# A change to a kernel

A Trainium2 kernel in raw Bass for eight cores. Each change is traced through the code before it is run; then its result is given, and at the end why.

## The inputs

From the reference program:

~~~python
D_MODEL = 1024
BATCH = 4
SEQ = 4096
DEPTH = 1
CHUNK = 64
N_META = 16
Q_BLOCK = 128
D_CONV = 512
CONV_WIDTH = 31
N_HEADS = 8
QK_NOPE = 64
QK_ROPE = 32
V_HEAD = 64
D_ATTN = N_HEADS * V_HEAD
Q_LORA = 384
KV_LORA = 256
ROPE_THETA = 10000.0
D_MIX = D_CONV + D_ATTN
D_IN = 2 * D_CONV + Q_LORA + KV_LORA + QK_ROPE
D_FF = 2816
FFN_CONV_WIDTH = 3
EPS = 1e-6
NEG = -1e30
def setup_inputs(seed: int = 0) -> dict:
    key = jax.random.key(seed)
    ks = jax.random.split(key, 24)
    f32 = jnp.float32
    def nrm(k, shape, scale):
        return jax.random.normal(k, shape, f32) * scale
    def gain(k, shape):
        return 1.0 + 0.02 * jax.random.normal(k, shape, f32)
    L = DEPTH
    return {
        'x': jax.random.normal(ks[0], (BATCH, SEQ, D_MODEL), f32),
        'meta_tokens': nrm(ks[1], (N_META, D_MODEL), 1.0),
        'mix_norm_g': gain(ks[2], (L, D_MODEL)),
        'w_in': nrm(ks[3], (L, D_MODEL, D_IN), D_MODEL ** -0.5),
        'q_norm_g': gain(ks[4], (L, Q_LORA)),
        'w_uq': nrm(ks[5], (L, Q_LORA, N_HEADS * (QK_NOPE + QK_ROPE)), Q_LORA ** -0.5),
        'kv_norm_g': gain(ks[6], (L, KV_LORA)),
        'w_ukv': nrm(ks[7], (L, KV_LORA, N_HEADS * (QK_NOPE + V_HEAD)), KV_LORA ** -0.5),
        'conv_w': nrm(ks[8], (L, CONV_WIDTH, D_CONV), CONV_WIDTH ** -0.5),
        'conv_b': nrm(ks[9], (L, D_CONV), 0.02),
        'conv_ln_g': gain(ks[10], (L, D_CONV)),
        'conv_ln_b': nrm(ks[11], (L, D_CONV), 0.02),
        'conv_out_g': gain(ks[12], (L, D_CONV)),
        'attn_out_g': gain(ks[13], (L, D_ATTN)),
        'w_out': nrm(ks[14], (L, D_MIX, D_MODEL), D_MIX ** -0.5),
        'ffn_norm_g': gain(ks[15], (L, D_MODEL)),
        'w_ffn_up': nrm(ks[16], (L, D_MODEL, 2 * D_FF), D_MODEL ** -0.5),
        'ffn_conv_w': nrm(ks[17], (L, FFN_CONV_WIDTH, 2 * D_FF), FFN_CONV_WIDTH ** -0.5),
        'ffn_conv_b': nrm(ks[18], (L, 2 * D_FF), 0.02),
        'w_ffn_down': nrm(ks[19], (L, D_FF, D_MODEL), D_FF ** -0.5),
        'final_norm_g': gain(ks[20], (D_MODEL,)),
    }
~~~

## The kernel

This version passes the check below. Parts that the changes do not touch are left out, as marked.

~~~python
import numpy as np
import ml_dtypes
from contextlib import ExitStack
import concourse.bass as bass
import concourse.mybir as mybir
from concourse.bass_utils import run_bass_kernel_spmd
F32 = mybir.dt.float32
BF = mybir.dt.bfloat16
AF = mybir.ActivationFunctionType
ALU = mybir.AluOpType
D = 1024
NWIN = 2080
HALO = 32
NOWN = 2048
NPRE = 2048
NMETA = 16
NK = NPRE + NMETA + NOWN
KOWN = NPRE + NMETA
EPS = 1e-6
SCALE = 96 ** -0.5
NEGM = -30000.0
UPAD = 30
V_GOUT = 0
V_CW = 8
V_CB = V_CW + 124
V_LG = V_CB + 4
V_LB = V_LG + 4
V_FW = V_LB + 4
V_FB = V_FW + 132
NV = V_FB + 44
FFN_MACROS = [[(32, 510), (542, 173)], [(715, 510), (1225, 173)], [(1398, 510), (1908, 172)]]
class Arena:
    def __init__(self, nc, lo=16512, hi=229344):
        self.nc = nc
        self.lo = lo
        self.hi = hi
        self.n = 0
    def _size(self, shape, dt):
        n = 1
        for x in shape[1:]:
            n *= x
        b = n * (2 if dt == BF else 4)
        return (b + 31) // 32 * 32
    def up(self, name, shape, dt=F32):
        sz = self._size(shape, dt)
        off = self.lo
        self.lo += sz
        assert self.lo <= self.hi, ("SBUF overflow", name, self.lo, self.hi)
        self.n += 1
        return self.nc.alloc_sbuf_tensor_at("%s_%d" % (name, self.n), list(shape), dt, offset=off)
    def down(self, name, shape, dt=F32):
        sz = self._size(shape, dt)
        self.hi -= sz
        assert self.lo <= self.hi, ("SBUF overflow", name, self.lo, self.hi)
        self.n += 1
        return self.nc.alloc_sbuf_tensor_at("%s_%d" % (name, self.n), list(shape), dt, offset=self.hi)
def blocks_of(n, bs=128):
    return [(r, min(bs, n - r)) for r in range(0, n, bs)]
def build():
    nc = bass.Bass("TRN2", target_bir_lowering=False)
    es = ExitStack()
    def dram(name, shape, dt=F32, out=False):
        return nc.dram_tensor(name, list(shape), dt, kind="ExternalOutput" if out else "ExternalInput")
    xw_d = dram("xw", [NWIN, D])
    xp_d = dram("xp", [NPRE, D])
    meta_d = dram("meta", [NMETA, D])
    csk_d = dram("csk", [128, 33, 32])
    csq_d = dram("csq", [128, 17, 32])
# ... lines 69 to 72 left out
    vecs_d = dram("vecs", [128, NV])
    gin_d = dram("gin", [128, D])
    gq_d = dram("gq", [128, 384])
    gkv_d = dram("gkv", [128, 256])
    gffn_d = dram("gffn", [128, D])
    gfin_d = dram("gfin", [128, D])
    win_d = dram("win", [128, 8, 1696])
# ... lines 80 to 86 left out
    A = Arena(nc)
    ident = A.up("ident", [128, 128], BF)
    onesm = A.up("onesm", [128, 128], BF)
    onecol = A.up("onecol", [128, 1], BF)
    onesf = A.up("onesf", [128, 64], F32)
    vecs = A.up("vecs", [128, NV])
    swT = A.up("swT", [128, 4, NWIN], BF)
    stat1 = A.up("stat1", [128, 34 * 3])
    statu = A.up("statu", [128, 50 * 3])
    statc = A.up("statc", [128, 18 * 6])
    statf = A.up("statf", [128, 18 * 3])
    statd = A.up("statd", [128, 18 * 3])
    ps = es.enter_context(nc.psum_tensor("ps", [128, 8, 512], F32))
    psb = ps.bitcast(BF)
    mark_persist = A.lo
    ckvnT = A.up("ckvnT", [128, 2, NK], BF)
    krotT = A.up("krotT", [32, NK], BF)
    cqnT = A.up("cqnT", [128, 3, NWIN], BF)
    wuq = A.up("wuq", [128, 3, 768], BF)
    wk = A.up("wk", [128, 2, 512], BF)
    wv = A.up("wv", [128, 2, 512], BF)
    mark_lat = A.lo
    diag = A.up("diag", [128, 4, 31, 128], BF)
    uT = A.up("uT", [128, 4, UPAD + NWIN], BF)
    mark1 = A.lo
    win = A.up("win", [128, 8, 1696], BF)
    gin = A.up("gin", [128, D])
    gq = A.up("gq", [128, 384])
    gkv = A.up("gkv", [128, 256])
    csk = A.up("csk", [128, 33, 32])
    csq = A.up("csq", [128, 17, 32])
    xts = [A.up("xt%d" % i, [128, D]) for i in range(3)]
    junk = A.up("junk", [128, D], BF)
    junku = A.up("junku", [128, 384], BF)
    nbs = [A.up("nb%d" % i, [128, D], BF) for i in range(2)]
    nTs = [A.up("nT%d" % i, [128, 8, 512], BF) for i in range(3)]
# ... lines 123 to 127 left out
    A.lo = mark1
# ... lines 129 to 133 left out
    A.lo = mark_lat
    wout = A.down("wout", [128, 8, D], BF)
    oT = A.down("oT", [128, 4, NWIN], BF)
    QT = A.up("QT", [128, 8, NWIN], BF)
# ... lines 138 to 146 left out
    A.lo = mark_persist
# ... lines 148 to 161 left out
    def sem(name):
        return es.enter_context(nc.semaphore(name))
    B1 = []
    for g in range(4):
        for bi, (r0, nb) in enumerate(blocks_of(512)):
# ... lines 167 to 170 left out
        for bi, (r0, nb) in enumerate(blocks_of(512)):
            B1.append((xw_d, HALO + g * 512 + r0, nb, r0, 6 + g, KOWN + g * 512 + r0, HALO + g * 512 + r0,
                       17 + g * 4 + bi, 1 + g * 4 + bi))
    NB1 = len(B1)
# ... lines 175 to 183 left out
    NU1 = len(U1)
    kv_order = [n for n, u in enumerate(U1) if u[1] == "kv"]
    q_order = [n for n, u in enumerate(U1) if u[1] == "q"]
    def units_of(b):
        return [n for n in (kv_at.get(b), q_at.get(b)) if n is not None]
    group_last = {}
    for b, blk in enumerate(B1):
        group_last[blk[4]] = b
    GL = []
    for g in range(5, 10):
        wcol = 0 if g == 5 else HALO + (g - 6) * 512
        ntok = HALO if g == 5 else 512
        for i in range(4):
            GL.append((g, i, wcol, ntok, group_last[g] + 5 + i))
    STEPS1 = max(NB1 + 9, GL[-1][4] + 2)
    s_ident = sem("ident_loaded")
    s_vecs = sem("vecs_loaded")
    s_mem = sem("pool_memsets")
    s_win = sem("win_loaded")
    s_w3 = sem("proj_weights_loaded")
    s_gains = sem("gains_loaded")
    s_x = [sem("x_loaded%d" % i) for i in range(3)]
    s_upad = sem("upad_zeroed")
    s_diag = sem("diag_built")
    s_xsq = sem("x_squared")
    s_xrt = sem("x_root")
    s_xrc = sem("x_rstd")
    s_nb = sem("x_normed")
    s_ptr = sem("x_transposed")
    s_nT = sem("nT_copied")
    s_plat = sem("lat_product")
    s_usq = sem("lat_squared")
    s_urt = sem("lat_root")
    s_urc = sem("lat_rstd")
    s_rope = sem("krot_parts")
    s_lat = sem("lat_normed")
    s_pltr = sem("lat_transposed")
    s_latT = sem("latT_copied")
    s_pglu = sem("glu_product")
    s_sig = sem("glu_sigmoid")
    s_glu = sem("glu_done")
    END1 = [(s_nT, NB1), (s_latT, NU1), (s_lat, NU1), (s_glu, 20), (s_diag, 124), (s_pltr, NU1), (s_pglu, 20), (s_nb, NB1)]
    C2 = [(0, HALO)] + [(HALO + g * 512, 512) for g in range(4)]
    s_pcv = sem("conv_product")
    s_y = sem("conv_biased")
    s_ybf = sem("conv_bf16")
    s_ysq = sem("conv_squared")
    s_pmean = sem("ln_mean")
    s_psq = sem("ln_meansq")
    s_mean = sem("ln_mean_copied")
    s_m2a = sem("ln_mean_squared")
# ... lines 235 to 258 left out
    def add_keys(h):
        for (c0, n) in key_tiles:
            U3.append(("K", h, c0, n))
# ... lines 262 to 296 left out
    NG, NE = len(gidx), len(eidx)
# ... lines 298 to 307 left out
    BL, UP, DN = [], [], []
# ... lines 309 to 320 left out
    NBL = [len(bl) for bl in BL]
# ... lines 322 to 345 left out
    s_pdn = sem("down_product")
    s_dadd = sem("down_added")
    s_dsq = sem("down_squared")
    s_drt = sem("down_root")
    s_drc = sem("down_rstd")
    s_dout = sem("down_out")
    s_out = sem("out_stored")
    NOUT = blo[3]
    def sp_program(e):
        e.dma_start(ident[:], ident_d.ap()).then_inc(s_ident, 16)
        e.dma_start(vecs[:], vecs_d.ap()).then_inc(s_vecs, 16)
        e.dma_start(gin[:], gin_d.ap()).then_inc(s_gains, 16)
        e.dma_start(gq[:], gq_d.ap()).then_inc(s_gains, 16)
        e.dma_start(gkv[:], gkv_d.ap()).then_inc(s_gains, 16)
        e.dma_start(csk[:], csk_d.ap()).then_inc(s_gains, 16)
        e.dma_start(csq[:], csq_d.ap()).then_inc(s_gains, 16)
        for b, (src, row, nb, r0, g, kcol, wcol, ck, cq) in enumerate(B1):
            if b >= 3:
                e.wait_ge(s_nb, b - 2)
            e.dma_start(xts[b % 3][:nb], src.ap()[row:row + nb, :]).then_inc(s_x[b % 3], 16)
        for (s, v) in END1 + END2:
            e.wait_ge(s, v)
        e.dma_start(csq3[:], csq4_d.ap()).then_inc(s_csq3, 16)
        for h in range(8):
            e.dma_start(QT[96:105, h, :], maskq_d.ap()).then_inc(s_msk, 16)
        for i in range(2):
            e.dma_start(KTs[i][96:105, :], maskk_d.ap()).then_inc(s_msk, 16)
            e.dma_start(KTs[i][64:96, :], krotT[:, :]).then_inc(s_msk, 16)
        for n in range(16):
            if n >= 2:
                e.wait_ge(s_wout, n - 1)
            kc, hf = n // 2, n % 2
            e.dma_start(wstage[n % 2][:], wout_d.ap()[:, kc, hf * 512:(hf + 1) * 512]).then_inc(s_wst[n % 2], 16)
        for (s, v) in END3:
            e.wait_ge(s, v)
        e.dma_start(gfin[:], gfin_d.ap()).then_inc(s_gains5, 16)
        e.dma_start(gffn[:], gffn_d.ap()).then_inc(s_gains5, 16)
        for mi in range(3):
            for k, (_, s, tok0, nb, col, hs) in enumerate(BL[mi]):
                n = blo[mi] + k
                if n >= 2:
                    e.wait_ge(s_h, 4 * (n - 1))
                e.dma_start(xt5[n % 2][:nb], xw_d.ap()[tok0:tok0 + nb, :]).then_inc(s_x5[n % 2], 16)
            for k, (_, s, tok0, nb, col, hs) in enumerate(BL[mi]):
                n = blo[mi] + k
                lo = max(tok0, s)
                e.wait_ge(s_dout, n + 1)
                e.dma_start(out_d.ap()[lo - HALO:tok0 + nb - HALO, :], outs[lo - tok0:nb, :]).then_inc(s_out, 16)
        e.wait_ge(s_out, 16 * NOUT)
    def pool_program(e):
        e.memset(onesm[:], 1.0 / 512.0).then_inc(s_mem, 1)
        e.memset(onecol[:], 1.0).then_inc(s_mem, 1)
        e.memset(onesf[:], 1.0).then_inc(s_mem, 1)
        for kc in range(8):
            e.dma_start(win[:, kc, :], win_d.ap()[:, kc, :], max_dma_last_dim=8192).then_inc(s_win, 16)
        for kc in range(3):
            e.dma_start(wuq[:, kc, :], wuq_d.ap()[:, kc, :], max_dma_last_dim=8192).then_inc(s_w3, 16)
        for kc in range(2):
            e.dma_start(wk[:, kc, :], wk_d.ap()[:, kc, :], max_dma_last_dim=8192).then_inc(s_w3, 16)
            e.dma_start(wv[:, kc, :], wv_d.ap()[:, kc, :], max_dma_last_dim=8192).then_inc(s_w3, 16)
        for (s, v) in END1 + END2:
            e.wait_ge(s, v)
        e.memset(rden[:], 0.0).then_inc(s_mem3, 1)
        e.memset(Vt[:, :, :, 64:65], 1.0).then_inc(s_mem3, 1)
        for (s, v) in END3:
            e.wait_ge(s, v)
        e.memset(actT[:], 0.0).then_inc(s_actz, 1)
        for mi in range(3):
            for k, (_, s, tok0, nb, col, hs) in enumerate(BL[mi]):
                n = blo[mi] + k
                if n >= 1:
                    e.wait_ge(s_pst, 2 * n)
                e.tensor_tensor(sqs[0][:, :, 0:nb], swT[:, :, tok0:tok0 + nb], swT[:, :, tok0:tok0 + nb], ALU.mult).then_inc(s_sq5, 1)
                e.tensor_tensor(sqs[1][:, :, 0:nb], oT[:, :, tok0:tok0 + nb], oT[:, :, tok0:tok0 + nb], ALU.mult).then_inc(s_sq5, 1)
            for j in range(22):
                w = mi * 22 + j
                if w >= 2:
                    e.wait_ge(s_pup, 2 * (w - 1))
                e.dma_start(wups[w % 2][:], wup_d.ap()[j], max_dma_last_dim=8192).then_inc(s_wup[w % 2], 16)
                if mi == 0:
                    e.dma_start(wdn[:, j, :], wdn_d.ap()[:, j, :], max_dma_last_dim=8192).then_inc(s_wdn, 16)
    def pe_stage1(e):
        e.wait_ge(s_ident, 16)
        glu_at = {gl[4]: m for m, gl in enumerate(GL)}
        for t in range(STEPS1):
            b = t - 7
            if 0 <= b < NB1:
                nb = B1[b][2]
                for n in units_of(b):
                    _, kind, k = U1[n]
                    tb = 2 + n % 2
                    e.wait_ge(s_lat, n + 1)
                    if n >= 2:
                        e.wait_ge(s_latT, n - 1)
                    if kind == "kv":
                        e.transpose(psb[:, tb, 0:nb], latkv[k % 2][:nb, 0:128], ident[:nb, :nb])
                        e.transpose(psb[:, tb, 128:128 + nb], latkv[k % 2][:nb, 128:256], ident[:nb, :nb])
                        e.transpose(psb[0:32, tb, 256:256 + nb], krot_sb[k % 2][:nb, 0:32], ident[:nb, :nb]).then_inc(s_pltr, 1)
                    else:
                        e.transpose(psb[:, tb, 0:nb], latq[k % 2][:nb, 0:128], ident[:nb, :nb])
                        e.transpose(psb[:, tb, 128:128 + nb], latq[k % 2][:nb, 128:256], ident[:nb, :nb])
                        e.transpose(psb[:, tb, 256:256 + nb], latq[k % 2][:nb, 256:384], ident[:nb, :nb]).then_inc(s_pltr, 1)
            if t in glu_at:
                m = glu_at[t]
                g, i, wcol, ntok, _ = GL[m]
                nT = nTs[g % 3]
                e.wait_ge(s_nT, group_last[g] + 1)
                if m >= 1:
                    e.wait_ge(s_glu, m)
                for kc in range(8):
                    e.matmul(ps[:, 6, 0:ntok], win[:, kc, i * 128:(i + 1) * 128], nT[:, kc, 0:ntok], start=(kc == 0), stop=(kc == 7))
                for kc in range(8):
                    mm = e.matmul(ps[:, 7, 0:ntok], win[:, kc, 512 + i * 128:512 + (i + 1) * 128], nT[:, kc, 0:ntok], start=(kc == 0), stop=(kc == 7))
                mm.then_inc(s_pglu, 1)
            b = t - 5
            if 0 <= b < NB1:
                nb, r0, g = B1[b][2], B1[b][3], B1[b][4]
                nT = nTs[g % 3]
                if b == 0:
                    e.wait_ge(s_win, 128)
                e.wait_ge(s_nT, b + 1)
                for n in units_of(b):
                    _, kind, k = U1[n]
                    bank = 4 + n % 2
                    if n >= 2:
                        e.wait_ge(s_lat, n - 1)
                    lo, w = (1408, 288) if kind == "kv" else (1024, 384)
                    for kc in range(8):
                        mm = e.matmul(ps[:nb, bank, 0:w], nT[:, kc, r0:r0 + nb], win[:, kc, lo:lo + w], start=(kc == 0), stop=(kc == 7))
                    mm.then_inc(s_plat, 1)
            b = t - 3
            if 0 <= b < NB1:
                nb = B1[b][2]
                e.wait_ge(s_nb, b + 1)
                if b >= 2:
                    e.wait_ge(s_nT, b - 1)
                for kc in range(8):
                    mm = e.transpose(psb[:, b % 2, kc * 128:kc * 128 + nb], nbs[b % 2][:nb, kc * 128:(kc + 1) * 128], ident[:nb, :nb])
                mm.then_inc(s_ptr, 1)
    def pe_stage2(e):
        for (s, v) in END1:
            e.wait_ge(s, v)
        e.wait_ge(s_mem, 3)
        for ti, (c0, n) in enumerate(C2):
            for i in range(4):
                k = ti * 4 + i
# ... lines 492 to 648 left out
        for k, (_, s, tok0, nb, col, hs) in enumerate(bl):
# ... lines 650 to 659 left out
    def pe_program(e):
        pe_stage1(e)
        pe_stage2(e)
        pe_stage3a(e)
        pe_stage3b(e)
        for mi in range(3):
            pe_stage5(e, mi)
    def act_stage1(e):
        glu_at = {gl[4] + 1: m for m, gl in enumerate(GL)}
        for t in range(STEPS1):
            b = t - 8
            if 0 <= b < NB1:
                nb, kcol, wcol = B1[b][2], B1[b][5], B1[b][6]
                for n in units_of(b):
                    tb = 2 + n % 2
                    e.wait_ge(s_pltr, n + 1)
                    if U1[n][1] == "kv":
                        src = psb[:, tb, 0:256].rearrange("p (k t) -> p k t", k=2)[:, :, 0:nb]
                        e.activation(ckvnT[:, :, kcol:kcol + nb], src, AF.Copy)
                        e.activation(krotT[0:32, kcol:kcol + nb], psb[0:32, tb, 256:256 + nb], AF.Copy).then_inc(s_latT, 1)
                    else:
                        src = psb[:, tb, 0:384].rearrange("p (k t) -> p k t", k=3)[:, :, 0:nb]
                        e.activation(cqnT[:, :, wcol:wcol + nb], src, AF.Copy).then_inc(s_latT, 1)
            if t in glu_at:
                m = glu_at[t]
                ntok = GL[m][3]
                e.wait_ge(s_pglu, m + 1)
                if m >= 2:
                    e.wait_ge(s_glu, m - 1)
                e.activation(sig_sb[m % 2][:, 0:ntok], ps[:, 7, 0:ntok], AF.Sigmoid).then_inc(s_sig, 1)
            b = t - 6
            if 0 <= b < NB1:
                nb = B1[b][2]
                for n in units_of(b):
                    w = 256 if U1[n][1] == "kv" else 384
                    e.wait_ge(s_plat, n + 1)
                    e.activation(junku[:nb, 0:w], ps[:nb, 4 + n % 2, 0:w], AF.Square, accum_out=statu[:nb, 3 * n + 0:3 * n + 1]).then_inc(s_usq, 1)
                    e.wait_ge(s_usq, n + 1)
                    e.activation(statu[:nb, 3 * n + 1:3 * n + 2], statu[:nb, 3 * n + 0:3 * n + 1], AF.Sqrt, bias=EPS, scale=1.0 / w).then_inc(s_urt, 1)
            b = t - 4
            if 0 <= b < NB1:
                nb, r0, g = B1[b][2], B1[b][3], B1[b][4]
                e.wait_ge(s_ptr, b + 1)
                if g >= 3 and r0 == 0:
                    e.wait_ge(s_plat, units_of(group_last[g - 3])[-1] + 1)
                    if g - 3 >= 5:
                        e.wait_ge(s_pglu, 4 * (g - 3 - 5) + 4)
                src = psb[:, b % 2, :].rearrange("p (k t) -> p k t", k=8)[:, :, 0:nb]
                e.activation(nTs[g % 3][:, :, r0:r0 + nb], src, AF.Copy).then_inc(s_nT, 1)
            b = t - 2
            if 0 <= b < NB1:
                nb = B1[b][2]
                e.wait_ge(s_xsq, b + 1)
                e.activation(stat1[:nb, 3 * b + 1:3 * b + 2], stat1[:nb, 3 * b + 0:3 * b + 1], AF.Sqrt, bias=EPS, scale=1.0 / D).then_inc(s_xrt, 1)
            b = t - 1
            if 0 <= b < NB1:
                nb = B1[b][2]
                e.wait_ge(s_x[b % 3], 16 * (b // 3 + 1))
                e.activation(junk[:nb], xts[b % 3][:nb], AF.Square, accum_out=stat1[:nb, 3 * b + 0:3 * b + 1]).then_inc(s_xsq, 1)
    def act_stage2(e):
        for (s, v) in END1:
            e.wait_ge(s, v)
        e.wait_ge(s_vecs, 16)
        for ti, (c0, n) in enumerate(C2):
            for i in range(4):
                k = ti * 4 + i
                e.wait_ge(s_pcv, k + 1)
                if ti >= 1:
                    e.wait_ge(s_t1, 4 * (ti - 1) + i + 1)
                    e.wait_ge(s_psq, ti)
                e.activation(y_sb[:, i, 0:n], ps[:, k % 4, 0:n], AF.Identity, bias=vecs[:, V_CB + i:V_CB + i + 1]).then_inc(s_y, 1)
                e.wait_ge(s_y, k + 1)
                e.activation(ysq[:, i, 0:n], y_sb[:, i, 0:n], AF.Square).then_inc(s_ysq, 1)
            e.wait_ge(s_pmean, ti + 1)
            if ti >= 1:
                e.wait_ge(s_t2, 4 * ti)
            e.activation(stat[:, 0, 0:n], ps[:, 4, 0:n], AF.Copy).then_inc(s_mean, 1)
            e.activation(stat[:, 1, 0:n], ps[:, 4, 0:n], AF.Square).then_inc(s_m2a, 1)
            e.wait_ge(s_var, 2 * ti + 2)
            e.activation(stat[:, 1, 0:n], stat[:, 1, 0:n], AF.Sqrt).then_inc(s_sq2, 1)
            for i in range(4):
                k = ti * 4 + i
                e.wait_ge(s_t2, k + 1)
                e.activation(swT[:, i, c0:c0 + n], tmp2[k % 2][:, 0:n], AF.Silu, bias=vecs[:, V_LB + i:V_LB + i + 1],
                             scale=vecs[:, V_LG + i:V_LG + i + 1]).then_inc(s_sw, 1)
    def act_stage3a(e):
        for (s, v) in END2:
            e.wait_ge(s, v)
        e.wait_ge(s_mem3, 2)
        for bi, (c0, nk) in enumerate(key_blocks):
            e.wait_ge(s_pv0, bi + 1)
            src = ps[:nk, 6 + bi % 2, :].rearrange("p (h d) -> p h d", h=8)
            e.activation(Vt[:nk, bi, :, 0:64], src, AF.Copy).then_inc(s_v, 1)
        for t in range(17 + 3):
            bi = t - 3
            if bi >= 0:
                c0, nb = win_blocks[bi]
                e.wait_ge(s_pqt, bi + 1)
                src = psb[0:96, 4 + bi % 2, :].rearrange("p (h t) -> p h t", h=8)[:, :, 0:nb]
                e.activation(QT[0:96, :, c0:c0 + nb], src, AF.Copy).then_inc(s_qt, 1)
            bi = t - 1
            if 0 <= bi < 17:
                c0, nb = win_blocks[bi]
                for half in range(2):
# ... lines 764 to 767 left out
                    dst = qbf[bi % 2][:nb, half * 384:(half + 1) * 384].rearrange("p (h d) -> p h d", h=4)
                    e.activation(dst[:, :, 0:64], src[:, :, 0:64], AF.Copy).then_inc(s_qn, 1)
    def act_stage3b(e):
        for u, un in enumerate(U3):
            if un[0] != "G":
                continue
            _, h, qc, nq, grp, first, last = un
            g = gidx[u]
            gs, nk, qo = len(grp), grp[0][1], grp[0][4]
            b0 = 2 * (slot[u] % 3)
            e.wait_ge(s_qk, g + 1)
            if g >= 2:
                e.wait_ge(s_pv, g - 1)
            e.activation(PTs[g % 2][:nk, 0:gs, qo:nq], ps[:nk, b0:b0 + gs, qo:nq], AF.Exp, scale=SCALE).then_inc(s_exp, 1)
    def act_stage5(e, mi):
        bl = BL[mi]
# ... lines 784 to 787 left out
        for t in range(len(bl) + 7):
            k = t - 7
            if 0 <= k < len(bl):
# ... lines 791 to 795 left out
                src = psb[:, 4 + k % 2, :].rearrange("p (k t) -> p k t", k=8)[:, :, 0:nb]
                e.activation(nT2[:, :, col:col + nb], src, AF.Copy).then_inc(s_nT2, 1)
            k = t - 5
            if 0 <= k < len(bl):
                n = n0 + k
                nb, hs = bl[k][3], bl[k][5]
                e.wait_ge(s_h, 4 * n + 4)
                e.activation(junk5[:nb], h1[:nb, hs, :], AF.Square, accum_out=statf[:nb, 3 * n + 0:3 * n + 1]).then_inc(s_hsq, 1)
                e.wait_ge(s_hsq, n + 1)
                e.activation(statf[:nb, 3 * n + 1:3 * n + 2], statf[:nb, 3 * n + 0:3 * n + 1], AF.Sqrt, bias=EPS, scale=1.0 / D).then_inc(s_hrt, 1)
            k = t - 2
            if 0 <= k < len(bl):
                n = n0 + k
                nb = bl[k][3]
                for z in range(2):
                    e.wait_ge(s_pst, 2 * n + z + 1)
                    e.activation(statc[:nb, 6 * n + 3 * z:6 * n + 3 * z + 1], ps[:nb, 6 + z, 0:1], AF.Copy).then_inc(s_cst, 1)
                    e.wait_ge(s_cst, 2 * n + z + 1)
                    e.activation(statc[:nb, 6 * n + 3 * z + 1:6 * n + 3 * z + 2], statc[:nb, 6 * n + 3 * z:6 * n + 3 * z + 1], AF.Sqrt, bias=EPS, scale=1.0 / 512).then_inc(s_crt, 1)
        NU = len(UP[mi])
        for t in range(NU + 2):
# ... lines 817 to 825 left out
            if k < NU:
# ... lines 827 to 831 left out
                for z in range(2):
                    cc = j + 22 * z
                    e.activation(accs[2 * (uq % 2) + z][:, 0:n], ps[:, 2 * (k % 3) + z, 2:n + 2], AF.Identity,
                                 bias=vecs[:, V_FB + cc:V_FB + cc + 1], scale=vecs[:, V_FW + cc * 3 + 2:V_FW + cc * 3 + 3]).then_inc(s_acc, 1)
        for k in range(len(bl)):
            n = n0 + k
            nb, hs = bl[k][3], bl[k][5]
            e.wait_ge(s_dadd, 2 * n + 2)
            e.activation(junk5[:nb], h1[:nb, hs, :], AF.Square, accum_out=statd[:nb, 3 * n + 0:3 * n + 1]).then_inc(s_dsq, 1)
            e.wait_ge(s_dsq, n + 1)
            e.activation(statd[:nb, 3 * n + 1:3 * n + 2], statd[:nb, 3 * n + 0:3 * n + 1], AF.Sqrt, bias=EPS, scale=1.0 / D).then_inc(s_drt, 1)
    def act_program(e):
        act_stage1(e)
        act_stage2(e)
        act_stage3a(e)
        act_stage3b(e)
        for mi in range(3):
            act_stage5(e, mi)
    def dve_stage1(e):
        e.memset(uT[:, :, 0:UPAD], 0.0).then_inc(s_upad, 1)
        e.wait_ge(s_vecs, 16)
        e.wait_ge(s_ident, 16)
        glu_at = {gl[4] + 1: m for m, gl in enumerate(GL)}
        for t in range(STEPS1):
            if t in glu_at:
                m = glu_at[t]
                g, i, wcol, ntok, _ = GL[m]
                e.wait_ge(s_sig, m + 1)
                e.tensor_tensor(uT[:, i, UPAD + wcol:UPAD + wcol + ntok], ps[:, 6, 0:ntok], sig_sb[m % 2][:, 0:ntok], ALU.mult).then_inc(s_glu, 1)
            b = t - 6
            if 0 <= b < NB1:
                nb, ck, cq = B1[b][2], B1[b][7], B1[b][8]
                for n in units_of(b):
                    _, kind, k = U1[n]
                    bank = 4 + n % 2
                    e.wait_ge(s_urt, n + 1)
                    e.reciprocal(statu[:nb, 3 * n + 2:3 * n + 3], statu[:nb, 3 * n + 1:3 * n + 2]).then_inc(s_urc, 1)
                    e.wait_ge(s_urc, n + 1)
                    if kind == "kv":
                        if k >= 2:
                            e.wait_ge(s_pltr, kv_order[k - 2] + 1)
                        x1 = ps[:nb, bank, 256:272]
                        x2 = ps[:nb, bank, 272:288]
                        cos = csk[:nb, ck, 0:16]
                        sin = csk[:nb, ck, 16:32]
                        kr = krot_sb[k % 2]
                        e.tensor_tensor(rtmp[:nb, 0, :], x1, cos, ALU.mult).then_inc(s_rope, 1)
                        e.tensor_tensor(rtmp[:nb, 1, :], x2, sin, ALU.mult).then_inc(s_rope, 1)
                        e.wait_ge(s_rope, 6 * k + 2)
                        e.tensor_tensor(kr[:nb, 0:16], rtmp[:nb, 0, :], rtmp[:nb, 1, :], ALU.subtract).then_inc(s_rope, 1)
                        e.tensor_tensor(rtmp[:nb, 2, :], x2, cos, ALU.mult).then_inc(s_rope, 1)
                        e.tensor_tensor(rtmp[:nb, 3, :], x1, sin, ALU.mult).then_inc(s_rope, 1)
                        e.wait_ge(s_rope, 6 * k + 5)
                        e.tensor_tensor(kr[:nb, 16:32], rtmp[:nb, 2, :], rtmp[:nb, 3, :], ALU.add).then_inc(s_rope, 1)
                        e.scalar_tensor_tensor(latkv[k % 2][:nb, 0:256], ps[:nb, bank, 0:256], statu[:nb, 3 * n + 2:3 * n + 3], gkv[:nb], ALU.mult, ALU.mult).then_inc(s_lat, 1)
                    else:
                        if k >= 2:
                            e.wait_ge(s_pltr, q_order[k - 2] + 1)
                        e.scalar_tensor_tensor(latq[k % 2][:nb, 0:384], ps[:nb, bank, 0:384], statu[:nb, 3 * n + 2:3 * n + 3], gq[:nb], ALU.mult, ALU.mult).then_inc(s_lat, 1)
            b = t - 2
            if 0 <= b < NB1:
                nb = B1[b][2]
                if b == 0:
                    e.wait_ge(s_gains, 16 * 5)
                e.wait_ge(s_xrt, b + 1)
                e.reciprocal(stat1[:nb, 3 * b + 2:3 * b + 3], stat1[:nb, 3 * b + 1:3 * b + 2]).then_inc(s_xrc, 1)
                e.wait_ge(s_xrc, b + 1)
                if b >= 2:
                    e.wait_ge(s_ptr, b - 1)
                e.scalar_tensor_tensor(nbs[b % 2][:nb], xts[b % 3][:nb], stat1[:nb, 3 * b + 2:3 * b + 3], gin[:nb], ALU.mult, ALU.mult).then_inc(s_nb, 1)
            if t in (4, 8, 12, 16):
                i = t // 4 - 1
                for k in range(31):
                    c = V_CW + i * 31 + k
                    e.tensor_scalar(diag[:, i, k, :], ident[:], vecs[:, c:c + 1], None, ALU.mult).then_inc(s_diag, 1)
    def dve_stage2(e):
        for (s, v) in END1:
            e.wait_ge(s, v)
        for ti, (c0, n) in enumerate(C2):
            for i in range(4):
                k = ti * 4 + i
                e.wait_ge(s_y, k + 1)
                if ti >= 1:
                    e.wait_ge(s_pmean, ti)
                e.tensor_copy(ybf[:, i, 0:n], y_sb[:, i, 0:n]).then_inc(s_ybf, 1)
            m2 = stat[:, 1, 0:n]
            e.wait_ge(s_m2a, ti + 1)
            e.wait_ge(s_psq, ti + 1)
            e.tensor_tensor(m2, ps[:, 5, 0:n], m2, ALU.subtract).then_inc(s_var, 1)
            e.wait_ge(s_var, 2 * ti + 1)
            e.tensor_scalar(m2, m2, EPS, None, ALU.add).then_inc(s_var, 1)
            e.wait_ge(s_sq2, ti + 1)
            e.reciprocal(stat[:, 2, 0:n], m2).then_inc(s_rs, 1)
            e.wait_ge(s_rs, ti + 1)
            for i in range(4):
                k = ti * 4 + i
                t = tmp2[k % 2][:, 0:n]
                if k >= 2:
                    e.wait_ge(s_sw, k - 1)
                e.tensor_tensor(t, y_sb[:, i, 0:n], stat[:, 0, 0:n], ALU.subtract).then_inc(s_t1, 1)
                e.wait_ge(s_t1, k + 1)
                e.tensor_tensor(t, t, stat[:, 2, 0:n], ALU.mult).then_inc(s_t2, 1)
    def dve_stage3a(e):
        for (s, v) in END2:
            e.wait_ge(s, v)
        for n in range(16):
            kc, hf = n // 2, n % 2
            e.wait_ge(s_wst[n % 2], 16 * (n // 2 + 1))
            e.tensor_scalar(wout[:, kc, hf * 512:(hf + 1) * 512], wstage[n % 2][:], vecs[:, V_GOUT + kc:V_GOUT + kc + 1], None, ALU.mult).then_inc(s_wout, 1)
        e.wait_ge(s_csq3, 16)
        for bi in range(17):
            c0, nb = win_blocks[bi]
            for half in range(2):
# ... lines 945 to 952 left out
                t = [rt3[:nb, i, 0:4, :] for i in range(4)]
                e.tensor_tensor(t[0], x1, cos, ALU.mult).then_inc(s_qr, 1)
                e.tensor_tensor(t[1], x2, sin, ALU.mult).then_inc(s_qr, 1)
                e.wait_ge(s_qr, 6 * k + 2)
                e.tensor_tensor(dst[:, :, 64:80], t[0], t[1], ALU.subtract).then_inc(s_qr, 1)
                e.tensor_tensor(t[2], x2, cos, ALU.mult).then_inc(s_qr, 1)
                e.tensor_tensor(t[3], x1, sin, ALU.mult).then_inc(s_qr, 1)
                e.wait_ge(s_qr, 6 * k + 5)
                e.tensor_tensor(dst[:, :, 80:96], t[2], t[3], ALU.add).then_inc(s_qr, 1)
    def dve_stage3b(e):
        for t in range(len(U3) + 11):
            u = t - 10
            if u in eidx:
# ... lines 966 to 968 left out
                e.wait_ge(s_obc, n + 1)
                e.tensor_tensor(oT[po:po + 64, h // 2, qc:qc + nq], osbs[n % 2][0:64, 0:nq], ps[0:64, 7, 0:nq], ALU.mult).then_inc(s_omul, 1)
            u = t - 5
            if u in eidx:
# ... lines 973 to 977 left out
                else:
                    e.wait_ge(s_mem3, 2)
                e.reciprocal(rden[64:65, 0:nq], osbs[n % 2][64:65, 0:nq]).then_inc(s_orc, 1)
            u = t - 4
            if u in eidx:
                _, h, qc, nq = U3[u]
                n = eidx[u]
                e.wait_ge(s_pv, sum(1 for x in gidx if x < u))
                if n >= 2:
                    e.wait_ge(s_omul, n - 1)
# ... lines 988 to 995 left out
    def dve_stage5(e, mi):
# ... lines 997 to 1003 left out
        for t in range(len(bl) + 6):
            k = t - 5
            if 0 <= k < len(bl):
                n = n0 + k
                nb, hs = bl[k][3], bl[k][5]
                e.wait_ge(s_hrt, n + 1)
                e.reciprocal(statf[:nb, 3 * n + 2:3 * n + 3], statf[:nb, 3 * n + 1:3 * n + 2]).then_inc(s_hrc, 1)
                e.wait_ge(s_hrc, n + 1)
                if n >= 1:
                    e.wait_ge(s_pn2, n)
                e.scalar_tensor_tensor(n2t[:nb], h1[:nb, hs, :], statf[:nb, 3 * n + 2:3 * n + 3], gffn[:nb], ALU.mult, ALU.mult).then_inc(s_n2, 1)
            k = t - 4
            if 0 <= k < len(bl):
                n = n0 + k
                nb, hs = bl[k][3], bl[k][5]
                for z in range(2):
                    e.wait_ge(s_crt, 2 * n + z + 1)
                    e.reciprocal(statc[:nb, 6 * n + 3 * z + 2:6 * n + 3 * z + 3], statc[:nb, 6 * n + 3 * z + 1:6 * n + 3 * z + 2]).then_inc(s_crc, 1)
                e.wait_ge(s_crc, 2 * n + 2)
                e.wait_ge(s_pmix, n + 1)
                e.wait_ge(s_x5[n % 2], 16 * (n // 2 + 1))
                if mi >= 1:
                    e.wait_ge(s_dout, blo[mi - 1] + min(hs + 1, NBL[mi - 1]))
                for half in range(2):
                    hv = h1[:nb, hs, half * 512:(half + 1) * 512]
                    e.scalar_tensor_tensor(hv, ps[:nb, half, :], statc[:nb, 6 * n + 2:6 * n + 3], xt5[n % 2][:nb, half * 512:(half + 1) * 512], ALU.mult, ALU.add).then_inc(s_h, 1)
                    e.wait_ge(s_h, 4 * n + 2 * half + 1)
                    e.scalar_tensor_tensor(hv, ps[:nb, 2 + half, :], statc[:nb, 6 * n + 5:6 * n + 6], hv, ALU.mult, ALU.add).then_inc(s_h, 1)
        NU = len(UP[mi])
        for t in range(NU + 2):
            k = t - 2
            if 0 <= k < NU:
# ... lines 1036 to 1038 left out
                if mi >= 1 and k == 0:
                    e.wait_ge(s_pdn, n0)
                e.tensor_tensor(actT[:, j, c0 + 2:c0 + 2 + n], sgs[uq % 2][:, 0:n], accs[2 * (uq % 2) + 1][:, 0:n], ALU.mult).then_inc(s_act, 1)
            k = t - 1
            if 0 <= k < NU:
                uq = mi * 44 + k
                j, si, c0, n = UP[mi][k]
                for z in range(2):
# ... lines 1047 to 1049 left out
                    e.wait_ge(s_acc, 2 * uq + 2)
                    e.scalar_tensor_tensor(ac, ps[:, bank, 1:n + 1], vecs[:, V_FW + cc * 3 + 1:V_FW + cc * 3 + 2], ac, ALU.mult, ALU.add).then_inc(s_tap, 1)
                    e.wait_ge(s_tap, 4 * uq + 2 * z + 1)
                    e.scalar_tensor_tensor(ac, ps[:, bank, 0:n], vecs[:, V_FW + cc * 3:V_FW + cc * 3 + 1], ac, ALU.mult, ALU.add).then_inc(s_tap, 1)
# ... lines 1054 to 1073 left out
    def dve_program(e):
        dve_stage1(e)
        dve_stage2(e)
        dve_stage3a(e)
        dve_stage3b(e)
        for mi in range(3):
            dve_stage5(e, mi)
# ... lines 1081 to 1088 left out
def _rows(v, n):
    return np.ascontiguousarray(np.asarray(v, np.float32).reshape(n, 128).T)
# ... lines 1091 to 1095 left out
    vecs = np.zeros((128, NV), np.float32)
# ... lines 1097 to 1130 left out
def _cs_table(pos, nblk_rows):
    inv = 1.0 / (10000.0 ** (np.arange(0, 32, 2, dtype=np.float32) / np.float32(32)))
    inv = inv.astype(np.float32)
    out = np.zeros((128, len(pos), 32), np.float32)
    for b, p in enumerate(pos):
        ang = (np.asarray(p, np.float32)[:, None] * inv[None, :]).astype(np.float32)
        out[:len(p), b, 0:16] = np.cos(ang)
        out[:len(p), b, 16:32] = np.sin(ang)
    return out
def _prep_core(inp, b, s):
# ... lines 1141 to 1164 left out
    c4[:, :, 0:64] = np.tile(m["csq"][:, :, 0:16], (1, 1, 4))
    c4[:, :, 64:128] = np.tile(m["csq"][:, :, 16:32], (1, 1, 4))
# ... lines 1167 to 1175 left out
_NC_CACHE = {}
# ... lines 1177 to 1192 left out
~~~

## The check

Each version is built for the chip and then run in the instruction-level simulator with its race detector on. The run must end, and the outputs must be finite and agree with the reference within bounds. A version can fail by a data race, a semaphore race, a deadlock, NaN or inf, wrong values, a read of memory that it has not written, or a refusal by the build. The simulator fills memory that was never written with NaN and refuses most reads of bytes that still belong to an earlier tile.

## Change 1, to the kernel above

~~~diff
--- before.py
+++ after.py
@@ -96,6 +96,7 @@
     statc = A.up("statc", [128, 18 * 6])
     statf = A.up("statf", [128, 18 * 3])
     statd = A.up("statd", [128, 18 * 3])
+    mhalf = A.up("mhalf", [128, 4])
     ps = es.enter_context(nc.psum_tensor("ps", [128, 8, 512], F32))
     psb = ps.bitcast(BF)
     mark_persist = A.lo
@@ -199,21 +200,26 @@
     s_ident = sem("ident_loaded")
     s_vecs = sem("vecs_loaded")
     s_mem = sem("pool_memsets")
-    s_win = sem("win_loaded")
+    s_wkv = sem("win_kv_loaded")
+    s_wq = sem("win_q_loaded")
+    s_wglu = sem("win_glu_loaded")
+    s_gin = sem("gin_loaded")
     s_w3 = sem("proj_weights_loaded")
     s_gains = sem("gains_loaded")
     s_x = [sem("x_loaded%d" % i) for i in range(3)]
     s_upad = sem("upad_zeroed")
     s_diag = sem("diag_built")
+    s_mhalf = sem("minus_half_set")
     s_xsq = sem("x_squared")
-    s_xrt = sem("x_root")
+    s_xme = sem("x_mean_eps")
     s_xrc = sem("x_rstd")
     s_nb = sem("x_normed")
     s_ptr = sem("x_transposed")
-    s_nT = sem("nT_copied")
+    s_nT = sem("nT_low_copied")
+    s_nTb = sem("nT_high_copied")
     s_plat = sem("lat_product")
     s_usq = sem("lat_squared")
-    s_urt = sem("lat_root")
+    s_ume = sem("lat_mean_eps")
     s_urc = sem("lat_rstd")
     s_rope = sem("krot_parts")
     s_lat = sem("lat_normed")
@@ -222,7 +228,7 @@
     s_pglu = sem("glu_product")
     s_sig = sem("glu_sigmoid")
     s_glu = sem("glu_done")
-    END1 = [(s_nT, NB1), (s_latT, NU1), (s_lat, NU1), (s_glu, 20), (s_diag, 124), (s_pltr, NU1), (s_pglu, 20), (s_nb, NB1)]
+    END1 = [(s_nT, NB1), (s_nTb, NB1), (s_latT, NU1), (s_lat, NU1), (s_glu, 20), (s_diag, 124), (s_pltr, NU1), (s_pglu, 20), (s_nb, NB1)]
     C2 = [(0, HALO)] + [(HALO + g * 512, 512) for g in range(4)]
     s_pcv = sem("conv_product")
     s_y = sem("conv_biased")
@@ -352,17 +358,21 @@
     s_out = sem("out_stored")
     NOUT = blo[3]
     def sp_program(e):
+        e.dma_start(xts[0][:], xp_d.ap()[0:128, :]).then_inc(s_x[0], 16)
+        e.dma_start(gin[:], gin_d.ap()).then_inc(s_gin, 16)
         e.dma_start(ident[:], ident_d.ap()).then_inc(s_ident, 16)
-        e.dma_start(vecs[:], vecs_d.ap()).then_inc(s_vecs, 16)
-        e.dma_start(gin[:], gin_d.ap()).then_inc(s_gains, 16)
-        e.dma_start(gq[:], gq_d.ap()).then_inc(s_gains, 16)
-        e.dma_start(gkv[:], gkv_d.ap()).then_inc(s_gains, 16)
-        e.dma_start(csk[:], csk_d.ap()).then_inc(s_gains, 16)
-        e.dma_start(csq[:], csq_d.ap()).then_inc(s_gains, 16)
         for b, (src, row, nb, r0, g, kcol, wcol, ck, cq) in enumerate(B1):
             if b >= 3:
                 e.wait_ge(s_nb, b - 2)
-            e.dma_start(xts[b % 3][:nb], src.ap()[row:row + nb, :]).then_inc(s_x[b % 3], 16)
+            if b >= 1:
+                e.dma_start(xts[b % 3][:nb], src.ap()[row:row + nb, :]).then_inc(s_x[b % 3], 16)
+            if b == 1:
+                e.dma_start(gkv[:], gkv_d.ap()).then_inc(s_gains, 16)
+                e.dma_start(csk[:], csk_d.ap()).then_inc(s_gains, 16)
+            if b == 2:
+                e.dma_start(vecs[:], vecs_d.ap()).then_inc(s_vecs, 16)
+                e.dma_start(gq[:], gq_d.ap()).then_inc(s_gains, 16)
+                e.dma_start(csq[:], csq_d.ap()).then_inc(s_gains, 16)
         for (s, v) in END1 + END2:
             e.wait_ge(s, v)
         e.dma_start(csq3[:], csq4_d.ap()).then_inc(s_csq3, 16)
@@ -396,13 +406,42 @@
         e.memset(onesm[:], 1.0 / 512.0).then_inc(s_mem, 1)
         e.memset(onecol[:], 1.0).then_inc(s_mem, 1)
         e.memset(onesf[:], 1.0).then_inc(s_mem, 1)
+        e.memset(mhalf[:], -0.5).then_inc(s_mhalf, 1)
+        e.dma_start(win[:, :, 1408:1696], win_d.ap()[:, :, 1408:1696], max_dma_last_dim=8192).then_inc(s_wkv, 16)
+        e.dma_start(win[:, :, 1024:1408], win_d.ap()[:, :, 1024:1408], max_dma_last_dim=8192).then_inc(s_wq, 16)
         for kc in range(8):
-            e.dma_start(win[:, kc, :], win_d.ap()[:, kc, :], max_dma_last_dim=8192).then_inc(s_win, 16)
+            e.dma_start(win[:, kc, 0:1024], win_d.ap()[:, kc, 0:1024], max_dma_last_dim=8192).then_inc(s_wglu, 16)
         for kc in range(3):
             e.dma_start(wuq[:, kc, :], wuq_d.ap()[:, kc, :], max_dma_last_dim=8192).then_inc(s_w3, 16)
         for kc in range(2):
             e.dma_start(wk[:, kc, :], wk_d.ap()[:, kc, :], max_dma_last_dim=8192).then_inc(s_w3, 16)
             e.dma_start(wv[:, kc, :], wv_d.ap()[:, kc, :], max_dma_last_dim=8192).then_inc(s_w3, 16)
+        e.wait_ge(s_mhalf, 1)
+        e.wait_ge(s_mem, 3)
+        for t in range(STEPS1):
+            b = t - 6
+            if 0 <= b < NB1:
+                nb = B1[b][2]
+                for n in units_of(b):
+                    e.wait_ge(s_usq, n + 1)
+                    e.tensor_scalar(statu[:nb, 3 * n + 1:3 * n + 2], statu[:nb, 3 * n:3 * n + 1], EPS, None, ALU.add).then_inc(s_ume, 1)
+                    e.wait_ge(s_ume, n + 1)
+                    e.tensor_tensor(statu[:nb, 3 * n + 2:3 * n + 3], statu[:nb, 3 * n + 1:3 * n + 2], mhalf[:nb, 0:1], ALU.pow).then_inc(s_urc, 1)
+            b = t - 1
+            if 0 <= b < NB1:
+                nb = B1[b][2]
+                e.wait_ge(s_xsq, b + 1)
+                e.tensor_scalar(stat1[:nb, 3 * b + 1:3 * b + 2], stat1[:nb, 3 * b:3 * b + 1], EPS, None, ALU.add).then_inc(s_xme, 1)
+                e.wait_ge(s_xme, b + 1)
+                e.tensor_tensor(stat1[:nb, 3 * b + 2:3 * b + 3], stat1[:nb, 3 * b + 1:3 * b + 2], mhalf[:nb, 0:1], ALU.pow).then_inc(s_xrc, 1)
+            if t >= 3:
+                if t == 3:
+                    e.wait_ge(s_ident, 16)
+                    e.wait_ge(s_vecs, 16)
+                for d in range(4 * (t - 3), min(124, 4 * (t - 2))):
+                    i, k = d // 31, d % 31
+                    c = V_CW + i * 31 + k
+                    e.tensor_scalar(diag[:, i, k, :], ident[:], vecs[:, c:c + 1], None, ALU.mult).then_inc(s_diag, 1)
         for (s, v) in END1 + END2:
             e.wait_ge(s, v)
         e.memset(rden[:], 0.0).then_inc(s_mem3, 1)
@@ -450,6 +489,9 @@
                 g, i, wcol, ntok, _ = GL[m]
                 nT = nTs[g % 3]
                 e.wait_ge(s_nT, group_last[g] + 1)
+                e.wait_ge(s_nTb, group_last[g] + 1)
+                if m == 0:
+                    e.wait_ge(s_wglu, 128)
                 if m >= 1:
                     e.wait_ge(s_glu, m)
                 for kc in range(8):
@@ -462,13 +504,16 @@
                 nb, r0, g = B1[b][2], B1[b][3], B1[b][4]
                 nT = nTs[g % 3]
                 if b == 0:
-                    e.wait_ge(s_win, 128)
+                    e.wait_ge(s_wkv, 16)
                 e.wait_ge(s_nT, b + 1)
+                e.wait_ge(s_nTb, b + 1)
                 for n in units_of(b):
                     _, kind, k = U1[n]
                     bank = 4 + n % 2
                     if n >= 2:
                         e.wait_ge(s_lat, n - 1)
+                    if kind == "q" and k == 0:
+                        e.wait_ge(s_wq, 16)
                     lo, w = (1408, 288) if kind == "kv" else (1024, 384)
                     for kc in range(8):
                         mm = e.matmul(ps[:nb, bank, 0:w], nT[:, kc, r0:r0 + nb], win[:, kc, lo:lo + w], start=(kc == 0), stop=(kc == 7))
@@ -479,6 +524,7 @@
                 e.wait_ge(s_nb, b + 1)
                 if b >= 2:
                     e.wait_ge(s_nT, b - 1)
+                    e.wait_ge(s_nTb, b - 1)
                 for kc in range(8):
                     mm = e.transpose(psb[:, b % 2, kc * 128:kc * 128 + nb], nbs[b % 2][:nb, kc * 128:(kc + 1) * 128], ident[:nb, :nb])
                 mm.then_inc(s_ptr, 1)
@@ -693,9 +739,9 @@
                 for n in units_of(b):
                     w = 256 if U1[n][1] == "kv" else 384
                     e.wait_ge(s_plat, n + 1)
-                    e.activation(junku[:nb, 0:w], ps[:nb, 4 + n % 2, 0:w], AF.Square, accum_out=statu[:nb, 3 * n + 0:3 * n + 1]).then_inc(s_usq, 1)
-                    e.wait_ge(s_usq, n + 1)
-                    e.activation(statu[:nb, 3 * n + 1:3 * n + 2], statu[:nb, 3 * n + 0:3 * n + 1], AF.Sqrt, bias=EPS, scale=1.0 / w).then_inc(s_urt, 1)
+                    if n >= 1:
+                        e.wait_ge(s_usq, n)
+                    e.activation(junku[:nb, 0:w], ps[:nb, 4 + n % 2, 0:w], AF.Square, scale=w ** -0.5, accum_out=statu[:nb, 3 * n + 0:3 * n + 1]).then_inc(s_usq, 1)
             b = t - 4
             if 0 <= b < NB1:
                 nb, r0, g = B1[b][2], B1[b][3], B1[b][4]
@@ -704,18 +750,15 @@
                     e.wait_ge(s_plat, units_of(group_last[g - 3])[-1] + 1)
                     if g - 3 >= 5:
                         e.wait_ge(s_pglu, 4 * (g - 3 - 5) + 4)
-                src = psb[:, b % 2, :].rearrange("p (k t) -> p k t", k=8)[:, :, 0:nb]
-                e.activation(nTs[g % 3][:, :, r0:r0 + nb], src, AF.Copy).then_inc(s_nT, 1)
-            b = t - 2
-            if 0 <= b < NB1:
-                nb = B1[b][2]
-                e.wait_ge(s_xsq, b + 1)
-                e.activation(stat1[:nb, 3 * b + 1:3 * b + 2], stat1[:nb, 3 * b + 0:3 * b + 1], AF.Sqrt, bias=EPS, scale=1.0 / D).then_inc(s_xrt, 1)
+                src = psb[:, b % 2, :].rearrange("p (k t) -> p k t", k=8)[:, 0:4, 0:nb]
+                e.activation(nTs[g % 3][:, 0:4, r0:r0 + nb], src, AF.Copy).then_inc(s_nT, 1)
             b = t - 1
             if 0 <= b < NB1:
                 nb = B1[b][2]
                 e.wait_ge(s_x[b % 3], 16 * (b // 3 + 1))
-                e.activation(junk[:nb], xts[b % 3][:nb], AF.Square, accum_out=stat1[:nb, 3 * b + 0:3 * b + 1]).then_inc(s_xsq, 1)
+                if b >= 1:
+                    e.wait_ge(s_xsq, b)
+                e.activation(junk[:nb], xts[b % 3][:nb], AF.Square, scale=D ** -0.5, accum_out=stat1[:nb, 3 * b + 0:3 * b + 1]).then_inc(s_xsq, 1)
     def act_stage2(e):
         for (s, v) in END1:
             e.wait_ge(s, v)
@@ -849,8 +892,6 @@
             act_stage5(e, mi)
     def dve_stage1(e):
         e.memset(uT[:, :, 0:UPAD], 0.0).then_inc(s_upad, 1)
-        e.wait_ge(s_vecs, 16)
-        e.wait_ge(s_ident, 16)
         glu_at = {gl[4] + 1: m for m, gl in enumerate(GL)}
         for t in range(STEPS1):
             if t in glu_at:
@@ -864,8 +905,8 @@
                 for n in units_of(b):
                     _, kind, k = U1[n]
                     bank = 4 + n % 2
-                    e.wait_ge(s_urt, n + 1)
-                    e.reciprocal(statu[:nb, 3 * n + 2:3 * n + 3], statu[:nb, 3 * n + 1:3 * n + 2]).then_inc(s_urc, 1)
+                    if n == 0:
+                        e.wait_ge(s_gains, 16 * 4)
                     e.wait_ge(s_urc, n + 1)
                     if kind == "kv":
                         if k >= 2:
@@ -888,22 +929,25 @@
                         if k >= 2:
                             e.wait_ge(s_pltr, q_order[k - 2] + 1)
                         e.scalar_tensor_tensor(latq[k % 2][:nb, 0:384], ps[:nb, bank, 0:384], statu[:nb, 3 * n + 2:3 * n + 3], gq[:nb], ALU.mult, ALU.mult).then_inc(s_lat, 1)
+            b = t - 4
+            if 0 <= b < NB1:
+                nb, r0, g = B1[b][2], B1[b][3], B1[b][4]
+                e.wait_ge(s_ptr, b + 1)
+                if g >= 3 and r0 == 0:
+                    e.wait_ge(s_plat, units_of(group_last[g - 3])[-1] + 1)
+                    if g - 3 >= 5:
+                        e.wait_ge(s_pglu, 4 * (g - 3 - 5) + 4)
+                src = psb[:, b % 2, :].rearrange("p (k t) -> p k t", k=8)[:, 4:8, 0:nb]
+                e.tensor_copy(nTs[g % 3][:, 4:8, r0:r0 + nb], src).then_inc(s_nTb, 1)
             b = t - 2
             if 0 <= b < NB1:
                 nb = B1[b][2]
                 if b == 0:
-                    e.wait_ge(s_gains, 16 * 5)
-                e.wait_ge(s_xrt, b + 1)
-                e.reciprocal(stat1[:nb, 3 * b + 2:3 * b + 3], stat1[:nb, 3 * b + 1:3 * b + 2]).then_inc(s_xrc, 1)
+                    e.wait_ge(s_gin, 16)
                 e.wait_ge(s_xrc, b + 1)
                 if b >= 2:
                     e.wait_ge(s_ptr, b - 1)
                 e.scalar_tensor_tensor(nbs[b % 2][:nb], xts[b % 3][:nb], stat1[:nb, 3 * b + 2:3 * b + 3], gin[:nb], ALU.mult, ALU.mult).then_inc(s_nb, 1)
-            if t in (4, 8, 12, 16):
-                i = t // 4 - 1
-                for k in range(31):
-                    c = V_CW + i * 31 + k
-                    e.tensor_scalar(diag[:, i, k, :], ident[:], vecs[:, c:c + 1], None, ALU.mult).then_inc(s_diag, 1)
     def dve_stage2(e):
         for (s, v) in END1:
             e.wait_ge(s, v)
~~~

### Trace

1. The hunks, in diff order.
- Arena: adds `mhalf` [128,4] fp32, 16 bytes padded to 32.
- Semaphores: `s_win` splits into `s_wkv`, `s_wq` and `s_wglu`. New are `s_gin`, `s_mhalf`, `s_xme`, `s_ume` and `s_nTb`. `s_xrt` and `s_urt` go. `END1` gains `(s_nTb, NB1)`.
- SP: block 0, `gin` and `ident` load first. `gkv`, `csk`, `vecs`, `gq` and `csq` move into the block loop.
- Pool: memset of `mhalf`, three column groups of `win`, then a step loop for mean+eps, power -0.5 and `diag`.
- PE: waits on `s_wglu`, `s_wkv`, `s_wq` and `s_nTb`.
- ACT: Square takes a scale, the Sqrts go, and the nT copy covers k 0:4 only.
- DVE: reciprocals and `diag` go, the first waits go, and a copy of nT k 4:8 from banks 0/1 is added.

2. Loads. `s_x[0]` gets 16 from the new first DMA, and `if b >= 1` skips the second one. ACT at b=0 waits `16 * (0 // 3 + 1)` = 16. At b=3 SP waits `s_nb` 1 before reloading `xts[0]`, and ACT waits 32. `s_gains` gets four DMAs (`gkv`, `csk`, `gq`, `csq`), 64 in all, and DVE waits `16 * 4` at n=0, the full total, so no partial count can satisfy it. `s_gin` is one DMA and one wait of 16. The `B1` rows of the first groups are left out, so that block 0 is `xp_d` rows 0:128 is not seen; `NPRE` and nb=128 fit it.

3. Weights. Columns 1408:1696, 1024:1408 and 0:1024 tile 1696 exactly. kv reads `lo, w = (1408, 288)` after `s_wkv` 16. The first q reads (1024, 384) after `e.wait_ge(s_wq, 16)`. GLU reads 0:1024 after `s_wglu` 128 = 8 x 16. The fp32-to-bf16 cast is issued by Pool, which the Trainium skill's DMA page requires for casts. That `U1` puts a kv unit at block 0 follows only if the omitted lines do so; the printed `kind` test fits.

4. Pool arithmetic. Square with `scale=D ** -0.5` accumulates the mean of squares, since scale is applied before the function. Pool adds EPS and raises to -0.5, giving the reciprocal root formerly built by Sqrt and reciprocal. For units the scale is 256 or 384 to the -0.5, the same means as before. All operands are fp32 SBUF, so Pool touches no PSUM. `e.wait_ge(s_xme, b + 1)` sits between Pool's add and its read, and likewise `s_ume`. `mhalf` is written under `s_mhalf`, waited at 1. Columns 3b, 3b+1 and 3b+2 are distinct bytes.

5. `diag`: t=3 makes d 0..3, t=20 makes 68..71, t=33 makes 120..123, and later ranges are empty. Total 124, matching `(s_diag, 124)`. Before t=3 Pool waits `s_ident` and `s_vecs`; SP issues `vecs` at b=2, ahead of any `s_nb` wait. DVE lost its own `s_vecs` wait, but its next printed use of `vecs` follows `END1`, whose `s_diag` count follows Pool's wait.

6. Deadlock? There are 34 blocks (16 + 1 + 1 + 16), so `STEPS1` = max(43, 43). At step t ACT waits only on PE's step t-1 and on loads or old DVE work. Pool at t waits on ACT's step t: `s_usq` for b=t-6, `s_xsq` for b=t-1. DVE at t needs `s_urc` from Pool's step t and `s_xrc` for b=t-2 from Pool's step t-1. PE at t needs DVE's step t-1 (`s_lat`, `s_nb`, `s_nTb`). Middle trip t=30: DVE copies block 26, the first of g=8, waiting `s_pglu` 4; those GLU products run at PE steps 22..25. For g=9, block 30 at t=34 waits 8, and PE reaches those at 26..29. Last trip t=42 closes the final GLU at m=19. No edge goes forward in steps, so there is no cycle.

7. Does removing DVE's own reciprocal wait leave a hazard on DVE? `rtmp` 0 and 1 of unit k are rewritten at k+1; the subtract that read them was covered by `e.wait_ge(s_rope, 6 * k + 5)`. `rtmp` 2 and 3 are rewritten only after `6 * (k + 1) + 2`, which needs the previous add. `latkv` and `krot_sb` wait `s_pltr`; `nbs` waits `s_ptr`. On ACT, `junk` and `junku` were separated by the Sqrt's wait; the new `e.wait_ge(s_xsq, b)` and `e.wait_ge(s_usq, n)` take over. These hold.

8. nT halves, by bytes. ACT writes `[:, 0:4, ...]` and DVE `[:, 4:8, ...]`, which are disjoint. The reuse waits on `s_plat` and `s_pglu` are repeated on DVE. PE waits both `s_nT` and `s_nTb` at b+1 before products, and both at b-1 before transposing again into bank b%2. `END1` covers the new copies before the memory is reused.

9. nT halves, by PSUM bank. `psb[:, b % 2, :]` is 1024 bf16, 2048 bytes, exactly one bank. Column k*128 places k 0:4 in bytes 0..1023 and k 4:8 in bytes 1024..2047 of that same bank, on the same partitions. Does anything order ACT's `e.activation(nTs[g % 3][:, 0:4, ...], src, AF.Copy)` against DVE's `e.tensor_copy(nTs[g % 3][:, 4:8, ...], src)`? Both wait `s_ptr` b+1; neither waits on the other's `s_nT` or `s_nTb`. At t=4, b=0, no unit work precedes either copy in its step, so both engines stand at `s_ptr` 1 and start together, each over 4*128 = 512 elements. The Trainium skill's PSUM page states that two engines on one bank and quadrant at once collide, ScalarE read against VectorE read included, even at disjoint columns, with wrong data for the readers.

10. Were such pairs ordered before? Bank 4+n%2 is read by ACT's Square and then by DVE only after `s_urc`, which follows `s_usq`. Bank 7 goes to ACT and bank 6 to DVE. So the split in step 9 is a new kind of access, one bank shared by two engines unordered. As bytes it is read against read, which by itself is no data race; only a check by bank would report it.

11. Remaining: arena growth is 32 bytes, and the full totals cannot be formed from the printed lines. Pool's power as `tensor_tensor` is the least usual operand; the Trainium skill does not say whether it is allowed.

12. Weighing: loads, counts, values and step order all close. The one open fault is the unordered shared-bank read by ACT and DVE, met at the first block on practically any schedule. The forecast is a PSUM bank conflict; the main doubt is whether the detector counts two reads.

Verdict before the run: it fails with a data race (chance of passing: 45 in 100).

### Result

The version failed with a data race.

~~~text
PsumBankConflict: PSUM bank conflict (core 0): DVE READ(ps) and the earlier Activation READ(ps) both use PSUM bank 0, partitions 0-31, and nothing orders them: the earlier instruction is Activation instruction #4 and engine DVE is only synchronized with Activation instructions through #2.
Prior Instruction I-11105 : ACT Activation out=[dt.bfloat16@nT0_34_76_set:[[4096, 128], [512, 4], [1, 128]]] in=[dt.bfloat16@ps_set:[[8192, 128], [1, 512]], 0, 1, 0] func=ActivationFunctionType.Copy  update:S[nT_low_copied]++1
Current Instruction I-15030 : DVE TensorCopy out=[dt.bfloat16@nT0_34_76_set+2048:[[4096, 128], [512, 4], [1, 128]]] in=[dt.bfloat16@ps_set+512:[[8192, 128], [1, 512]]]  update:S[nT_high_copied]++1
~~~

## Trying a fix

Step 9 found it: ACT's `nT_low_copied` and DVE's `nT_high_copied` copies both read `ps` bank 0, partitions 0-31; DVE knows ACT only through #2, not copy #4. DVE can wait for ACT's copy; moving a half elsewhere would need another bank, and stage 1 occupies all eight.

~~~diff
--- before.py
+++ after.py
@@ -938,4 +938,5 @@
                     if g - 3 >= 5:
                         e.wait_ge(s_pglu, 4 * (g - 3 - 5) + 4)
+                e.wait_ge(s_nT, b + 1)
                 src = psb[:, b % 2, :].rearrange("p (k t) -> p k t", k=8)[:, 4:8, 0:nb]
                 e.tensor_copy(nTs[g % 3][:, 4:8, r0:r0 + nb], src).then_inc(s_nTb, 1)
~~~

`s_nT` reaches b+1 only when ACT has finished block b, so DVE reads the bank afterwards; PE already waits for both copies before refilling it. ACT's step t needs only DVE work of earlier steps, so the new edge closes no cycle. Later `s_nT` increments follow the counted ones on ACT. The remaining risk is a second fault past the first block, in Pool's new work or stage 2; the trace found none. Chance of passing: 86 in 100.

The patched version passed the check.

The run confirms that the new wait removes the reported conflict and that no other fault showed; the patched version was not run on a chip. The patch cures the fault: ACT has finished its read of the bank before DVE starts. It keeps both halves of the split, but gives up the overlap of the two copies of one block. Making ACT wait for `s_nTb` before its copy would also order them.

## Why change 1 failed

The deciding rule, that two unordered engines may not access one bank in the same partitions, reads included, is in the message and in the Trainium skill's PSUM page. Before the change, ACT alone read banks 0 and 1 in stage 1, and PE's wait on `s_nT` ordered its next transposes behind that read. The page reports errors and wrong data for such a pair of reads, so results on a chip can be wrong; this kernel on a chip: not run.

The trace in hindsight. The forecast before the first run was right, and step 9 decided it. Step 6 has a false line: "ACT waits only on PE's step t-1 and on loads or old DVE work". ACT also waits on older PE steps, such as `s_pglu` 4 at t=30, finished at PE step 25, and on its own `s_usq` and `s_xsq`. Its line on PE is incomplete: `s_glu` m, which PE awaits at GLU step t, is given by DVE at that same step t, since DVE's `glu_at` is `gl[4] + 1`. For `s_lat` the line is false as well: where a block and the one before it have two units each, the wait `s_lat` n-1 before the products of block t-5 asks for a unit of block t-6, which DVE finishes at step t. PE's wait `s_latT` n-1 then asks for a unit of block t-8, which ACT copies at step t. The line on DVE leaves out `s_sig`, which ACT gives at step t. Within a step the waits run in the order ACT, Pool, DVE, PE, so the no-cycle result survives, and the patched version's wait of DVE on ACT follows the same order. The result settles the doubt of steps 10 and 12: two reads count. The patched version passed with the Pool power in it, which settles step 11's doubt for the build and simulator, and its doubt about space too. Steps 2, 3 and 6 took the block and unit order from partly omitted `B1` and `U1` lines, and the step order used for the fix rests on the same lines.

To carry over. When a PSUM evacuation is split between ScalarE and VectorE, work out the bank of each half in bytes. If both halves lie in one bank and quadrant, check that waits order the two accesses, directly or through another engine; when nothing orders them, even reads of disjoint columns conflict.
